# A change to a kernel

A Trainium2 kernel in raw Bass. Each change is traced through the code before it is run; then its result is given, and at the end why.

## The inputs

From the reference program:

~~~python
D_MODEL = 1024
BATCH = 1
SEQ = 256
DEPTH = 2
CHUNK = 64
N_MIXERS = 2
N_SSM_LAYERS = (DEPTH + N_MIXERS - 1) // N_MIXERS
N_ATTN_LAYERS = DEPTH // N_MIXERS
SSM_GROUP = 16
SSM_GROUPS = D_MODEL // SSM_GROUP
SSM_STATE = 64
DT_MIN = 1e-3
DT_MAX = 1e-1
DIFF_HEAD_DIM = 64
DIFF_HEADS = D_MODEL // (2 * DIFF_HEAD_DIM)
V_HEAD_DIM = 2 * DIFF_HEAD_DIM
ROPE_THETA = 10000.0
Q_BLOCK = 128
N_EXPERT_GROUPS = 4
EXPERTS_PER_GROUP = 8
TOP_K = 2
D_EXPERT = D_MODEL // 4
EPS = 1e-6
kernel_name = "hybrid_s5_diffattn_hiermoe_stream"
_drawn_inputs = setup_inputs
def setup_inputs(seed: int = 0) -> dict:
    key = jax.random.key(seed)
    ks = jax.random.split(key, 32)
    f32 = jnp.float32
    def nrm(k, shape, scale):
        return jax.random.normal(k, shape, f32) * scale
    NA, NB, L = N_SSM_LAYERS, N_ATTN_LAYERS, DEPTH
    G, P, HG = SSM_GROUPS, SSM_STATE, SSM_GROUP
    NG, NE, F = N_EXPERT_GROUPS, EXPERTS_PER_GROUP, D_EXPERT
    D = D_MODEL
    n_idx = jnp.arange(P, dtype=f32)
    return {
        'x': nrm(ks[0], (BATCH, SEQ, D), 1.0),
        'norm_mix_g': 1.0 + nrm(ks[1], (L, D), 0.02),
        'norm_ffn_g': 1.0 + nrm(ks[2], (L, D), 0.02),
        'final_norm_g': 1.0 + nrm(ks[3], (D,), 0.02),
        'ssm_w_in': nrm(ks[4], (NA, D, D), D ** -0.5),
        'ssm_lam_re': -0.5 + nrm(ks[5], (NA, G, P), 0.01),
        'ssm_lam_im': math.pi * n_idx + nrm(ks[6], (NA, G, P), 0.01),
        'ssm_log_dt': jax.random.uniform(ks[7], (NA, G), f32, math.log(DT_MIN), math.log(DT_MAX)),
        'ssm_b_re': nrm(ks[8], (NA, G, P, HG), (0.5 / HG) ** 0.5),
        'ssm_b_im': nrm(ks[9], (NA, G, P, HG), (0.5 / HG) ** 0.5),
        'ssm_c_re': nrm(ks[10], (NA, G, HG, P), (0.5 / P) ** 0.5),
        'ssm_c_im': nrm(ks[11], (NA, G, HG, P), (0.5 / P) ** 0.5),
        'ssm_d': nrm(ks[12], (NA, D), 1.0),
        'ssm_w_glu': nrm(ks[13], (NA, D, 2 * D), D ** -0.5),
        'attn_w_qkv': nrm(ks[14], (NB, D, 3 * D), D ** -0.5),
        'attn_lambda_q1': nrm(ks[15], (NB, DIFF_HEAD_DIM), 0.1),
        'attn_lambda_k1': nrm(ks[16], (NB, DIFF_HEAD_DIM), 0.1),
        'attn_lambda_q2': nrm(ks[17], (NB, DIFF_HEAD_DIM), 0.1),
        'attn_lambda_k2': nrm(ks[18], (NB, DIFF_HEAD_DIM), 0.1),
        'attn_subln_g': 1.0 + nrm(ks[19], (NB, V_HEAD_DIM), 0.02),
        'attn_w_o': nrm(ks[20], (NB, D, D), D ** -0.5),
        'moe_w_router_group': nrm(ks[21], (L, D, NG), D ** -0.5),
        'moe_b_router_group': nrm(ks[22], (L, NG), 0.01),
        'moe_w_router_expert': nrm(ks[23], (L, D, NG, NE), D ** -0.5),
        'moe_b_router_expert': nrm(ks[24], (L, NG, NE), 0.01),
        'moe_w_gate': nrm(ks[25], (L, NG, NE, D, F), D ** -0.5),
        'moe_w_up': nrm(ks[26], (L, NG, NE, D, F), D ** -0.5),
        'moe_w_down': nrm(ks[27], (L, NG, NE, F, D), F ** -0.5),
    }
def setup_inputs(seed=0):
    import zlib
    import numpy as np
    out = dict(_drawn_inputs(seed))
    spreads = {}
    factors = {'final_norm_g': 3.013, 'ssm_lam_re': 8.0, 'attn_subln_g': 3.108}
    for name, (base, spread) in spreads.items():
        noise = np.random.default_rng([zlib.crc32(name.encode()), seed]).standard_normal(out[name].shape)
        drawn = base * np.exp(spread * noise) if base else spread * noise
        out[name] = __import__('jax').numpy.asarray(drawn.astype(out[name].dtype))
    for name, factor in factors.items():
        out[name] = (out[name] * factor).astype(out[name].dtype)
    return out
~~~

## The kernel

This version passes the check below. Parts that the changes do not touch are left out, as marked.

~~~python
import math
from contextlib import ExitStack
import numpy as np
import concourse.bass as bass
from concourse import mybir
F32 = mybir.dt.float32
I32 = mybir.dt.int32
BF16 = mybir.dt.bfloat16
ALU = mybir.AluOpType
ACT = mybir.ActivationFunctionType
AX = mybir.AxisListType
P = 128
D = 1024
T = 256
TT = T // P
KD = D // P
EPS = 1e-6
SB = 4
M = T // SB
PAIRS = 32
PC = 32
OCT = 8
SEG = 8
# ... lines 24 to 29 left out
NQ = E // QE
# ... lines 31 to 36 left out
LATE = 8
# ... lines 38 to 50 left out
def slot_plan():
    dense = range(6 * NQ, 6 * NQ + 16)
    order, used, plan = [(s, None) for s in TURNS] + [(LATE, None)], list(DENSE), []
    for i in range(2 * 6 * NQ + 8):
        at = next(n for n, (s, _) in enumerate(order) if not (s == LATE and i in dense))
        if i == 6 * NQ + 16:
            at = next(n for n, (s, _) in enumerate(order) if s == LATE)
# ... lines 58 to 74 left out
    for tt in range(TT):
# ... lines 76 to 80 left out
def spread(ap, axis, n):
    a = ap.unsqueeze(axis)
    shape = list(a.shape)
    shape[axis] = n
    return a.to_broadcast(shape)
def build(nc, a, out):
    with ExitStack() as ctx:
# ... lines 88 to 90 left out
        def sem(name):
            return ctx.enter_context(nc.semaphore(name))
# ... lines 93 to 103 left out
        ps = ctx.enter_context(nc.psum_tensor("ps", [P, 8, 512], F32))
        ident = con[:, C_ID:C_ID + P]
        before = con[:, C_BEFORE:C_BEFORE + P]
        ones = con[:, C_ONES:C_ONES + P]
        def part(off, n):
# ... lines 109 to 115 stand in the diff
        sc2 = part(o, 64).rearrange("p (i r) -> p i r", i=2)
        o += 64
        dcol = part(o, 8)
        o += 8
        act_y = part(o, 1024).rearrange("p (b s n) -> p b s n", b=2, s=SB)
        bb0 = part(o, 1024)
        o += 1024
        skip = part(o, 256).rearrange("p (q c) -> p q c", q=KD)
        o += 256
        drep = part(o, 128)
        o += 128
        assert o <= 18400
        U4 = gains[:].rearrange("p a n -> p (a n)").rearrange("p (r m) -> p r m", r=PAIRS)
        gT = xr[:].rearrange("p a k q -> p (a k q)").rearrange("p (c t) -> p c t", c=KD)
        bb1 = xr[:, 1, :, :].rearrange("p k q -> p (k q)")
        BB = [v.rearrange("p (r c) -> p r c", r=PAIRS) for v in (bb0, bb1)]
        pre = ring[:, 3:6, :].rearrange("p u n -> p (u n)")
        first_of, second_of = pre[:, 0:4096], ring[:, 2, :]
        W1 = [v[:, 0:2048].rearrange("p (i r j c) -> p i r j c", i=2, r=OCT, j=SB) for v in (first_of, second_of)]
        W1T = [v[:, 2048:4096].rearrange("p (i r c) -> p i r c", i=2, r=OCT) for v in (first_of, second_of)]
        Bn = pre[:, 4096:5120].rearrange("p (i r c) -> p i r c", i=2, r=PAIRS)
        mu = pre[:, 4096:4864].rearrange("p (i n r) -> p i n r", i=3, n=SEG)
        Bb = pre[:, 5120:6144].rearrange("p (i r c) -> p i r c", i=2, r=PAIRS)
        Cn = pre[:, 6144:7168].rearrange("p (i c s) -> p i c s", i=2, c=KD)
        Cc = pre[:, 7168:8192].rearrange("p (i r c) -> p i r c", i=2, r=PAIRS)
        Cb = pre[:, 8192:10240].rearrange("p (i r c) -> p i r c", i=2, r=PAIRS)
        t1 = pre[:, 10240:10752]
        lam = pre[0:32, 11264:12288].rearrange("p (n c) -> p n c", c=P)
        lam2 = work[0:32, 12352:13376].rearrange("p (n c) -> p n c", c=P)
        t3 = xr[:, 0, 0:4, :].rearrange("p k q -> p (k q)")
        t4 = xr[:, 0, 4:8, :].rearrange("p k q -> p (k q)")
        scanP, scanQ = (hT[:, 4 * n:4 * n + 4, :].rearrange("p k t -> p (k t)") for n in range(2))
        powers_ps = ps[:, 6, 0:480].rearrange("p (i j r) -> p i j r", i=3, j=5)
        second_ps = ps[:, 7, :]
# ... lines 150 to 155 stand in the diff
        sel = part(o, 128).bitcast(BF16).rearrange("p (a s) -> p a s", a=TT)
        o += 128
        scw = part(o, 256).rearrange("p (a s) -> p a s", a=TT)
        o += 256
        sil = part(o, 256)
# ... lines 161 to 194 left out
        at = part(9216, 512)
# ... lines 196 to 200 left out
        Pb = xr[:].rearrange("p a k q -> p a (k q)").rearrange("p b (i n) -> p b i n", i=2)
        atT = gains[:, 0, :].rearrange("p (b n) -> p b n", b=2)
# ... lines 203 to 208 stand in the diff
        out_done = sem("out_done")
        dstep, pstep = sem("dve_steps"), sem("pool_steps")
        squares, var_ready, root_ready, normed = (sem(n) for n in ("squares", "var_ready", "root_ready", "normed"))
        hT_psum, hT_ready = sem("hT_psum"), sem("hT_ready")
# ... lines 213 to 219 stand in the diff
        part_ready, rest_ready = sem("part_ready"), sem("rest_ready")
        k_done, k_ready, f_ready, v_done, v_kept_x = (sem(n) for n in ("k_done", "k_ready", "f_ready", "v_done", "v_kept_x"))
        bbar_ready, block_b, pow_ready = sem("bbar_ready"), sem("block_b"), sem("pow_ready")
        state = sem("state")
        y_done, gelu_ready, g_turned, g_ready = (sem(n) for n in ("y_done", "gelu_ready", "g_turned", "g_ready"))
        glu_done, sig_ready, glu_prod = sem("glu_done"), sem("sig_ready"), sem("glu_prod")
        logits_turned, logits_kept = sem("logits_turned"), sem("logits_kept")
        logits_done, gate_sub, gate_exp, mask_ready, pos_done, cum_ready = (
            sem(n) for n in ("logits_done", "gate_sub", "gate_exp", "mask_ready", "pos_done", "cum_ready"))
        sel_ready, scw_ready, gathered, xg_ready = (sem(n) for n in ("sel_ready", "scw_ready", "gathered", "xg_ready"))
        gate_done, gu_done, sil_ready, hid_ready, turned = (
            sem(n) for n in ("gate_done", "gu_done", "sil_ready", "hid_ready", "turned"))
        down_done, y0_ready, y1_ready, scat0, scat1 = (
            sem(n) for n in ("down_done", "y0_ready", "y1_ready", "scat0", "scat1"))
        back_ready, x_new = sem("back_ready"), sem("x_new")
        qkv_done, qkv_kept, v_kept, qk_turned, qkT_ready = (
            sem(n) for n in ("qkv_done", "qkv_kept", "v_kept", "qk_turned", "qkT_ready"))
        lam_sum, lam_exp = sem("lam_sum"), sem("lam_exp")
        scores_done, peak_ready, exp_ready, att_ready, att_turned, attT_ready, av_done = (
            sem(n) for n in ("scores_done", "peak_ready", "exp_ready", "att_ready", "att_turned", "attT_ready", "av_done"))
        osq, ovar, oroot, o_ready, o_turned, oT_ready, wo_done = (
            sem(n) for n in ("osq", "ovar", "oroot", "o_ready", "o_turned", "oT_ready", "wo_done"))
        final_ready = sem("final_ready")
        places = [ring[:, u, :] for u in range(UNITS)] + [part(10208, UNIT), part(10208 + UNIT, UNIT), part(6112, UNIT)]
        win = [v.rearrange("p (k n) -> p k n", k=KD) for v in places]
# ... lines 245 to 260 left out
            return eng.value_load(cum[l][0:1, NQ + q + 1:NQ + q + 2], min_val=1, max_val=MOST)
        def first_item(eng, l):
            return 0 if l == 0 else eng.value_load(cum[0][0:1, 2 * NQ:2 * NQ + 1], min_val=1, max_val=MOST) + 1
        def stack(copy, b, n):
            quad, j = n // 4, n % 4
# ... lines 266 to 271 stand in the diff
            sp.dma_start(x[:], a["x"].rearrange("b (a p) d -> p (b a) d", p=P)).then_inc(s_x, 16)
            sp.dma_start(con[:], a["con"]).then_inc(s_con, 16)
            def columns(i, w, c0, kp):
                u = i if i < UNITS else slot_of(i)
                src = w.rearrange("(p k) n -> p k n" if kp else "(k p) n -> p k n", k=KD)
                sp.dma_start(win[u], src[:, :, c0:c0 + 512]).then_inc(landed[u], 16)
            sp.dma_start(gains[:, 0, :], a["norm_mix_g"][0].partition_broadcast(P)).then_inc(s_gain0, 16)
            columns(0, a["ssm_w_in"][0], 0, True)
            for i, n in enumerate(("re", "im")):
                sp.dma_start(Bn[:, i, :, :], a["ssm_b_" + n][0].rearrange("(r g) p h -> (g p) r h", g=2)).then_inc(s_bc, 16)
                sp.dma_start(Cn[:, i, :, :], a["ssm_c_" + n][0].rearrange("(c g) h p -> (g h) c p", g=8)).then_inc(s_bc, 16)
            columns(1, a["ssm_w_in"][0], 512, True)
            for l in range(2):
                sp.dma_start(wr[:, l, :, 0:NG], a["moe_w_router_group"][l].rearrange("(p k) n -> p k n", k=KD)).then_inc(s_router, 16)
                sp.dma_start(wr[:, l, :, NG:], a["moe_w_router_expert"][l].rearrange("(p k) g e -> p k (g e)", k=KD)).then_inc(s_router, 16)
                sp.dma_start(rb[:, l, 0:NG], a["moe_b_router_group"][l].partition_broadcast(P)).then_inc(s_router, 16)
                sp.dma_start(rb[:, l, NG:], a["moe_b_router_expert"][l].rearrange("g e -> (g e)").partition_broadcast(P)).then_inc(s_router, 16)
            def whole(l, q, j):
# ... lines 290 to 294 left out
                src = w[e0:e0 + 2, :].rearrange("e (p n) -> p e n", p=P)
                sp.dma_start(places[slot_of(i)].rearrange("p (e n) -> p e n", e=2), src).then_inc(here, 16)
            def glu(half, c):
                u = GLU_AT[half][c]
                src = a["ssm_w_glu"][0].rearrange("(k p) n -> p k n", k=KD)
                c0 = 1024 * half + 512 * c
                sp.dma_start(win[u], src[:, :, c0:c0 + 512]).then_inc(landed[u], 16)
            sp.wait_ge(u_done, 4)
            glu(0, 0)
            sp.wait_ge(u_done, 8)
            glu(1, 0)
            sp.wait_ge(v_done, 8)
            glu(0, 1)
            glu(1, 1)
            sp.wait_ge(k_done, 4)
            sp.wait_ge(w2_ready, 4)
            sp.wait_ge(state, 4)
            whole(0, 0, 0)
            whole(0, 0, 1)
# ... lines 314 to 320 stand in the diff
            whole(0, 1, 0)
            whole(0, 1, 1)
            through = {}
            def freed(i):
# ... lines 325 to 327 left out
                if 6 * NQ <= last < 6 * NQ + 8:
                    c = last - 6 * NQ
                    if c < 6:
                        sp.wait_ge(qkv_done, 7 + c)
                    else:
                        sp.wait_ge(wo_done, c - 3)
                    return
                at = last if last < 6 * NQ else last - 6 * NQ - 8
                l, q, j = int(last > 6 * NQ), at // 6, at % 6
                if (l, q) not in through:
                    sp.wait_ge(cum_ready, l + 1)
                    through[l, q] = passes_through(sp, l, q)
                if j < 2:
                    sp.wait_ge(gate_done, through[l, q])
# ... lines 342 to 354 left out
            for i in range(6 * NQ):
                freed(unit(1, 0, i))
                if i == 8:
                    sp.wait_ge(wo_done, 4)
                whole(1, i // 6, i % 6)
            for tt in range(TT):
                sp.wait_ge(final_ready, tt + 1)
                sp.dma_start(out[0, tt * P:(tt + 1) * P, :], xr[:, tt, :, :].rearrange("p k q -> p (k q)")).then_inc(out_done, 16)
            sp.wait_ge(out_done, 32)
        @block.gpsimd
        def _(pool):
            def gain(i, src):
                pool.dma_start(gains[:, i % 2, :], src.partition_broadcast(P)).then_inc(s_gain, 16)
# ... lines 368 to 370 left out
            def clear(v, pieces):
                n = v.shape[1] // pieces
                for k in range(pieces):
                    ins = pool.memset(v[:, n * k:n * k + n], 0.0)
                ins.then_inc(cleared, 1)
            clear(first_of[:, 0:2048], 2)
# ... lines 377 to 386 stand in the diff
            n = 0
            for o in range(PAIRS // OCT):
                pr = slice(OCT * o, OCT * o + OCT)
                pw = lambda i: spread(Pw[:, i, 1:5, pr].rearrange("p j r -> p r j"), 3, 16)
                cc = lambda i: spread(Cc[:, i, pr, :], 2, SB)
                for i in range(2):
                    pool.tensor_tensor(v4(t3), pw(0 if i == 0 else 2), cc(0), ALU.mult).then_inc(pstep, 1)
                    pool_link(pool.tensor_tensor(v4(t4), pw(1 if i == 0 else 0), cc(1), ALU.mult), n + 2)
                    for g in range(2):
                        h = slice(64 * g, 64 * g + 64)
                        dst = W2[h, i, pr, :].rearrange("p r (s c) -> p r s c", s=SB)[:, :, :, 16 * g:16 * g + 16]
# ... lines 398 to 402 left out
                pool.sem_inc(w2_ready, 1)
            clear(part(0, 4096), 4)
            pool.wait_ge(y_done, 4)
# ... lines 406 to 411 left out
            for i, g in ((2, a["norm_mix_g"][1]), (3, a["norm_ffn_g"][1]), (4, a["final_norm_g"])):
                pool.wait_ge(s_gain, 16 * (i - 1))
                pool.wait_ge(normed, 2 * (i - 1))
                if i == 4:
                    pool.wait_ge(mixed, 8)
# ... lines 417 to 420 left out
        def _(act):
            def dma(dst, src, s):
                act.dma_start(dst, src).then_inc(s, 16)
# ... lines 424 to 430 stand in the diff
            def norm(i, added, first, both):
                if i > 0:
                    act.activation(small[:, 40:41], con[:, C_TURN:C_TURN + 1], ACT.Sqrt)
                for tt in range(TT):
                    if i in (2, 4):
                        if tt == 0:
                            act.wait_ge(scat1, first)
                        elif i == 2:
                            act.wait_ge(x_new, 1)
                        square(tt, total_S[tt])
                    else:
                        act.wait_ge(added, both if tt else first)
                        square(tt, x[:, tt, :])
                act.wait_ge(var_ready, i + 1)
                act.activation(small[:, 12:14], small[:, 10:12], ACT.Sqrt).then_inc(root_ready, 1)
                if i < 4:
                    act.wait_ge(hT_psum, i + 1)
# ... lines 448 to 454 stand in the diff
            act.wait_ge(s_x, 16)
            for tt in range(TT):
# ... lines 457 to 463 left out
            for b in range(4):
                act.copy(hT[:, 2 * b:2 * b + 2, :].rearrange("p k t -> p (k t)"), ps[:, b, :]).then_inc(hT_ready, 1)
            act.wait_ge(c_psum, 1)
            for i in range(2):
                act.copy(Cc[:, i, :, :].rearrange("p r c -> p (r c)"), ps[:, 4 + i, :]).then_inc(c_ready, 1)
            act.wait_ge(cleared, 2)
# ... lines 470 to 475 left out
            act.wait_ge(cleared, 6)
            for i in range(2):
                for g in range(2):
                    h = slice(64 * g, 64 * g + 64)
                    act.copy(BB[i][h, :, 16 * g:16 * g + 16], Bb[h, i, :, :]).then_inc(block_b, 1)
            def first(o):
# ... lines 482 to 485 left out
                for i in range(2):
                    act.copy(W1[o % 2][:, i, :, 0, :], BB[i][:, OCT * o:OCT * o + OCT, :]).then_inc(w1_first, 1)
            def keep_w1T(o, i):
                act.wait_ge(w1_turned, 2 * o + i + 1)
                if o >= 2:
# ... lines 491 to 509 stand in the diff
                act.wait_ge(u_done, 2 * b + 2)
                for n in ns:
                    stack(act.copy, b, n).then_inc(u4_ready, 1)
            first(0)
            first(1)
            act.wait_ge(normed, 2)
# ... lines 516 to 522 left out
            keep_w1T(1, 1)
# ... lines 524 to 533 stand in the diff
            own(0)
            own(1)
            def gelu(o):
                act.wait_ge(y_done, o + 1)
                if o >= 2:
                    act.wait_ge(g_turned, o - 1)
                act.activation(act_y[:, o % 2, :, :].rearrange("p s (r c) -> p r s c", r=4),
# ... lines 541 to 548 stand in the diff
            keep_g(0)
            keep_g(1)
            gelu(2)
# ... lines 552 to 562 stand in the diff
                act.copy(parts[0], xr[:]).then_inc(part_ready, 1)
# ... lines 564 to 567 left out
                for i in range(2):
                    act.wait_ge(rest_ready, 2 * l + i + 1)
                    act.copy(parts[i + 1], xr[:]).then_inc(part_ready, 1)
                act.wait_ge(cum_ready, l + 1)
                act.wait_ge(gathered, 2 * first_item(act, l) + 2)
                act.copy(xg[:, 4:8, :].rearrange("p k s -> p (k s)"), ps[:, 5, :]).then_inc(xg_ready, 1)
                for q in range(NQ):
                    n0, passes = passes_of(act, l, q)
                    with act.Fori(0, passes) as p:
# ... lines 577 to 582 left out
                        act.copy(turned_both, ps[:, 7, :]).then_inc(back_ready, 1)
                        act.wait_ge(gathered, 2 * n + 2 * l + 4)
                        act.copy(xg[:, 4:8, :].rearrange("p k s -> p (k s)"), ps[:, 5, :]).then_inc(xg_ready, 1)
# ... lines 586 to 592 stand in the diff
            dma(subg, a["attn_subln_g"][0].partition_broadcast(P), s_att)
            norm(2, scat1, total + 1, total + 1)
            act.wait_ge(lam_sum, 1)
            act.activation(asm[:, 2:4], asm[:, 0:2], ACT.Exp).then_inc(lam_exp, 1)
            def keep_v(tt):
                for c in range(4, 6):
                    act.wait_ge(qkv_done, 6 * tt + c + 1)
                    act.copy(vv[:, tt, 512 * c - 2048:512 * c - 1536], ps[:, c if tt == 0 else c % 2, :]).then_inc(v_kept, 1)
# ... lines 601 to 665 left out
        def _(dve):
            count = [0]
            def link(ins):
                count[0] += 1
                ins.then_inc(dstep, 1)
                dve.wait_ge(dstep, count[0])
            TTo, TS, STT, RED = dve.tensor_tensor, dve.tensor_scalar, dve.scalar_tensor_tensor, dve.tensor_reduce
            def norm(i):
                dve.wait_ge(squares, 2 * i + 2)
                TS(small[:, 10:12], small[:, 8:10], 1.0 / D, EPS, ALU.mult, ALU.add).then_inc(var_ready, 1)
                dve.wait_ge(root_ready, i + 1)
                link(dve.reciprocal(small[:, 14:16], small[:, 12:14]))
                if i == 0:
                    dve.wait_ge(s_gain0, 16)
                else:
                    dve.wait_ge(s_gain, 16 * i)
                for tt in range(TT):
                    if i < 4:
                        STT(xr[:, tt, :, :], x[:, tt, :].rearrange("p (q k) -> p k q", k=KD), small[:, 14 + tt:15 + tt],
                            gains[:, i % 2, :].rearrange("p (q k) -> p k q", k=KD), ALU.mult, ALU.mult).then_inc(normed, 1)
                    else:
# ... lines 687 to 692 stand in the diff
            dtb = spread(small[0:32, 2:4], 2, 64)
# ... lines 694 to 709 left out
            dve.sem_inc(arg_ready, 1)
# ... lines 711 to 718 left out
            for tt in range(TT):
                STT(xr[:, tt, :, :], x[:, tt, :].rearrange("p (q k) -> p k q", k=KD), small[:, 14 + tt:15 + tt],
                    gains[:, 0, :].rearrange("p (q k) -> p k q", k=KD), ALU.mult, ALU.mult).then_inc(normed, 1)
# ... lines 722 to 734 left out
            dve.sem_inc(lam_ready, 1)
# ... lines 736 to 742 stand in the diff
            link(dve.tensor_copy(dcol, ps[:, 3, 192:200]))
            def cmul(dst, n, v, w):
# ... lines 745 to 757 left out
            dve.sem_inc(pow_ready, 1)
# ... lines 759 to 765 left out
            dve.sem_inc(bbar_ready, 1)
            TTo(skip, spread(con[:, C_SKIP:C_SKIP + PC], 1, KD), spread(dcol, 2, PC), ALU.mult)
            v3 = lambda v: v[:, 0:OCT * 48].rearrange("p (r j c) -> p r j c", r=OCT, j=3)
            dve.wait_ge(cleared, 4)
            def weights(o):
                pr = slice(OCT * o, OCT * o + OCT)
                pw = lambda i: spread(powers_ps[:, i, 1:4, pr].rearrange("p j r -> p r j"), 3, 16)
                bb = lambda i: spread(Bb[:, i, pr, :], 2, 3)
                if o >= 2:
                    dve.wait_ge(w1_turned, 2 * o - 2)
                for i in range(2):
                    TTo(v3(t1), pw(0), bb(i), ALU.mult)
                    link(TTo(v3(second_ps), pw(1), bb(1 - i), ALU.mult))
                    for g in range(2):
                        h = slice(64 * g, 64 * g + 64)
                        ins = TTo(W1[o % 2][h, i, :, 1:4, 16 * g:16 * g + 16], v3(t1)[h], v3(second_ps)[h],
                                  ALU.add if i else ALU.subtract)
                        if g == 0:
                            ins.then_inc(dstep, 1)
                            count[0] += 1
                    link(ins)
# ... lines 787 to 857 stand in the diff
                link(TTo(tmp, v, spread(best, 2, n), ALU.is_equal))
                link(STT(tmp, tmp, -16.0, spread(con[:, C_SLOT:C_SLOT + n], 1, TT), ALU.mult, ALU.add))
                link(RED(least, tmp, AX.X, ALU.min))
                link(TTo(dst, tmp, spread(least, 2, n), ALU.is_equal))
            def moe(l):
# ... lines 863 to 870 left out
                TTo(r(8, 4), gl, spread(c2(0), 2, NG), ALU.subtract).then_inc(gate_sub, 1)
# ... lines 872 to 999 left out
            def rotate(tt, c):
# ... lines 1001 to 1008 left out
                src = ps[:, c if tt == 0 else c % 2, :].rearrange("p (h n) -> p h n", h=8)
# ... lines 1010 to 1087 left out
        def _(pe):
            mm = pe.matmul
            def turn(i):
                for tt in range(TT):
                    pe.wait_ge(normed, 2 * i + 1 + tt)
# ... lines 1093 to 1096 left out
            for first in (turned, down_done, scat0, scat1):
                pe.sem_inc(first, 1)
            pe.wait_ge(s_con, 16)
            turn(0)
            def inputs(c):
# ... lines 1102 to 1105 left out
                for k in range(KD):
# ... lines 1107 to 1110 left out
                    ins = mm(ps[:, c // 2, 256 * (c % 2):256 * (c % 2) + 256], win[c // 4][:, k, P * (c % 4):P * (c % 4) + P],
                             hT[:, k, :], start=(k == 0), stop=(k == KD - 1))
# ... lines 1113 to 1118 stand in the diff
                pe.wait_ge(s_bc, 64)
                idg = ident.rearrange("p (r g h) -> p r g h", g=2, h=16)
                for i in range(2):
                    for q in range(KD):
                        for g in range(2):
                            ins = mm(ps[64 * g:64 * g + 64, 4 + i, 64 * q:64 * q + 64], Cn[:, i, q, :], idg[:, :, g, :],
                                     start=True, stop=True)
                ins.then_inc(c_psum, 1)
            def turn_w1(o, i):
                if i == 0:
# ... lines 1129 to 1138 stand in the diff
                    ins = pe.transpose(ps[:, (6 if late else 4) + r // 4, P * (r % 4):P * (r % 4) + P],
                                       W1[o % 2][:, i, r, :, :].rearrange("p j c -> p (j c)"), ident)
                ins.then_inc(w1_turned, 1)
            def drive(o):
                pe.wait_ge(w1T_ready, 4 * o + 4)
                pe.wait_ge(u4_ready, 64)
                if o >= 2:
                    pe.wait_ge(v_kept_x, 2 * o - 2)
                for r in range(OCT):
                    for i in range(2):
                        ins = mm(ps[:, 2 * (o % 2) + r // 4, P * (r % 4) + 64 * i:P * (r % 4) + 64 * i + 64], W1T[o % 2][:, i, r, :],
                                 U4[:, OCT * o + r, :], start=True, stop=True)
                    if r % 4 == 3:
                        ins.then_inc(v_done, 1)
            def taps(o):
# ... lines 1154 to 1167 stand in the diff
            turn_params()
            for c in range(1, 4):
# ... lines 1170 to 1178 left out
            turn_w1(2, 0)
            turn_w1(2, 1)
# ... lines 1181 to 1204 stand in the diff
                pe.wait_ge(gelu_ready, o + 1)
                for i in range(SB):
                    ins = pe.transpose(ps[:, o, P * i:P * i + P], act_y[:, o % 2, i, :], ident)
                ins.then_inc(g_turned, 1)
# ... lines 1209 to 1221 stand in the diff
            y(0)
# ... lines 1223 to 1240 stand in the diff
                for k in range(KD):
                    if k % 2 == 0:
                        pe.wait_ge(hT_ready, 8 * l + 5 + k // 2)
                    ins = mm(ps[0:NG + E, 4, 0:T], wr[:, l, k, :], hT[:, k, :], start=(k == 0), stop=(k == KD - 1))
# ... lines 1245 to 1254 left out
                mm(ps[:, 5, 192:224], ones, msk[:, 1, :], start=False, stop=True).then_inc(pos_done, 1)
# ... lines 1256 to 1288 left out
                for q in range(NQ):
                    n0, passes = passes_of(pe, l, q)
                    with pe.Fori(0, passes) as p:
# ... lines 1292 to 1309 left out
                        for half, (y_here, scat) in enumerate(((y0_ready, scat0), (y1_ready, scat1))):
                            pe.wait_ge(y_here, n + 1)
                            for tt in range(TT):
                                ins = mm(ps[:, 2 * tt + half, :], swT[:, P * tt:P * tt + P],
                                         yy[:, 512 * half:512 * half + 512], start=False, stop=True, skip_group_check=True)
# ... lines 1315 to 1321 stand in the diff
            turn(1)
            moe(0)
# ... lines 1324 to 1464 left out
~~~

## The check

Each version is built for the chip and then run in the instruction-level simulator with its race detector on. The run must end, and the outputs must be finite and agree with the reference within bounds. A version can fail by a data race, a semaphore race, a deadlock, NaN or inf, wrong values, a read of memory that it has not written, or a refusal by the build. The simulator fills memory that was never written with NaN and refuses most reads of bytes that still belong to an earlier tile. The race detector takes semaphore waits and drains, with what follows from them, as order. Queue order serves between TensorE's matmuls and transposes, except in the row-tile case below; on another engine it does not order a compute instruction's write after an earlier compute instruction's read, whatever the distance. It also counts as data races, when nothing orders them, two engines on one PSUM bank and 32-partition quadrant, reads included; two matmuls from different row tiles of one tiling mode into one bank and quadrant; and two Pool instructions in which different Q7 cores both read or both write the same 16 partitions, the cores being counted from each operand's start partition. A wait on an engine's compute instruction covers its earlier compute instructions. Most reads of SBUF or PSUM bytes last written under another tensor's name are refused, padding included.

## Change 1, to the kernel above

~~~diff
--- before.py
+++ after.py
@@ -109,7 +109,7 @@
             return work[:, off:off + n]
         Fw = part(0, 4096).rearrange("p (r c) -> p r c", r=PAIRS)
         W2 = part(4096, 8192).rearrange("p (i r c) -> p i r c", i=2, r=PAIRS)
-        X = part(12288, 64 * M).rearrange("p (i r m) -> p i r m", i=2, r=PAIRS)
+        X = part(12288, 64 * M).rearrange("p (i l r h) -> p i l r h", i=2, l=SEG, r=PAIRS)
         o = 12288 + 64 * M
         Pw = part(o, 3 * 5 * PAIRS).rearrange("p (i j r) -> p i j r", i=3, j=5)
         o += 480
@@ -150,6 +150,8 @@
         lam_ps = ps[:, 3, 0:128].rearrange("p (n r) -> p n r", n=4)
         sig = part(0, 1024).rearrange("p (n c) -> p n c", n=2)
         GLU_AT = ((0, 3), (1, 2))
+        GLU_OUT = (4, 6, 0, 4)
+        GLU_ORDER = (0, 2, 1, 3)
         o = 0
         xg = part(o, 1024).rearrange("p (k s) -> p k s", k=KD)
         o += 1024
@@ -203,6 +205,7 @@
         groups = [(0, 0, 4, 4, 6, 7, 0), (0, 4, 4, 4, 6, 7, 0),
                   (1, 0, 2, 0, 4, 6, 0), (1, 2, 2, 2, 4, 6, 256), (1, 4, 2, 0, 4, 7, 0), (1, 6, 2, 2, 4, 7, 256)]
         exps = [8, 16, 20, 24, 28, 32]
+        s_d = sem("d_in")
         s_con, s_x, s_lam, s_bc, s_router, s_gain0, s_gain, s_att = (
             sem(n) for n in ("con_in", "x_in", "lam_in", "bc_in", "router_in", "gain0_in", "gain_in", "att_in"))
         landed = [sem(f"landed{u}") for u in range(SLOTN)]
@@ -213,7 +216,7 @@
         mixed = sem("mixed")
         dt_ready, er_ready, arg_ready, sin_ready = (sem(n) for n in ("dt_ready", "er_ready", "arg_ready", "sin_ready"))
         lam_ready, lam_psum, c_psum, c_ready = (sem(n) for n in ("lam_ready", "lam_psum", "c_psum", "c_ready"))
-        cleared = sem("cleared")
+        cleared, half_clear = sem("cleared"), sem("half_clear")
         u_done, u4_ready = sem("u_done"), sem("u4_ready")
         w1_ready, w1_first, w2_ready, w1_turned, w1T_ready = (
             sem(n) for n in ("w1_ready", "w1_first", "w2_ready", "w1_turned", "w1T_ready"))
@@ -266,6 +269,13 @@
             ups = ps[:, b, :].rearrange("p (c m s) -> p c m s", c=2, s=SB)
             dst = U4[32 * j:32 * j + 32, :, :].rearrange("p (c a) m -> p c a m", a=4)[:, 2 * b:2 * b + 2, quad, :]
             return copy(dst, ups[32 * quad:32 * quad + 32, :, :, SB - 1 - j])
+        def inputs_kept(copy, o, b):
+            src = ps[:, 2 * (o % 2) + b, :].rearrange("p (r i h l) -> p i r h l", r=4, i=2, l=SEG)
+            pr = slice(OCT * o + 4 * b, OCT * o + 4 * b + 4)
+            for i in range(2):
+                copy(X[:, i, 0, pr, 1:SEG], src[:, i, :, 0:SEG - 1, SEG - 1])
+                ins = copy(X[:, i, 1:SEG, pr, :].rearrange("p l r h -> p r h l"), src[:, i, :, :, 0:SEG - 1])
+            return ins
         block = ctx.enter_context(nc.Block())
         @block.sync
         def _(sp):
@@ -314,7 +324,7 @@
             sp.wait_ge(g_turned, 4)
             whole(0, 0, 2)
             whole(0, 0, 3)
-            sp.wait_ge(glu_done, 2)
+            sp.wait_ge(glu_done, 3)
             whole(0, 0, 4)
             whole(0, 0, 5)
             sp.wait_ge(glu_done, 4)
@@ -377,10 +387,12 @@
             clear(pre[:, 8192:10240], 2)
             clear(bb0, 1)
             clear(second_of[:, 0:2048], 2)
-            clear(part(4096, 8192), 8)
+            pool.wait_ge(normed, 2)
+            clear(part(8192, 4096), 4)
             pool.wait_ge(hT_psum, 1)
             clear(bb1, 1)
             pool.wait_ge(cleared, 6)
+            pool.wait_ge(half_clear, 1)
             pool.wait_ge(pow_ready, 1)
             pool.wait_ge(c_ready, 2)
             v4 = lambda v: v.rearrange("p (r j c) -> p r j c", r=OCT, j=SB)
@@ -424,7 +436,7 @@
             dma(lam[:, 0, :], a["ssm_lam_re"][0].rearrange("(r g) p -> r (g p)", g=2), s_lam)
             dma(lam[:, 1, :], a["ssm_lam_im"][0].rearrange("(r g) p -> r (g p)", g=2), s_lam)
             dma(small[0:32, 0:2], a["ssm_log_dt"][0].rearrange("(r g) -> r g", g=2), s_lam)
-            dma(drep[0:8, :], a["ssm_d"][0].rearrange("(c p) -> c p", p=P), s_lam)
+            dma(drep[0:8, :], a["ssm_d"][0].rearrange("(c p) -> c p", p=P), s_d)
             def square(tt, src):
                 act.activation(xr[:, tt, :, :].rearrange("p k q -> p (k q)"), src, ACT.Square,
                                accum_out=small[:, 8 + tt:9 + tt]).then_inc(squares, 1)
@@ -448,7 +460,7 @@
                     for b in range(4):
                         act.copy(hT[:, 2 * b:2 * b + 2, :].rearrange("p k t -> p (k t)"),
                                  ps[:, (4 if i else 0) + b, :]).then_inc(hT_ready, 1)
-            act.wait_ge(s_lam, 64)
+            act.wait_ge(s_lam, 48)
             act.activation(small[0:32, 2:4], small[0:32, 0:2], ACT.Exp).then_inc(dt_ready, 1)
             act.wait_ge(er_ready, 1)
             act.activation(lam[:, 4, :], lam[:, 2, :], ACT.Exp).then_inc(sin_ready, 1)
@@ -491,19 +503,18 @@
                     act.wait_ge(v_done, 2 * o - 2)
                 for b in range(2):
                     act.copy(W1T[o % 2][:, i, 4 * b:4 * b + 4, :].rearrange("p r c -> p (r c)"),
-                             ps[:, (6 if (o, i) in ((2, 1), (3, 1)) else 4) + b, :]).then_inc(w1T_ready, 1)
+                             ps[:, (6 if (o, i) == (2, 1) else 4) + b, :]).then_inc(w1T_ready, 1)
             def keep_x(o):
                 for b in range(2):
                     act.wait_ge(v_done, 2 * o + b + 1)
-                    act.copy(X[:, :, OCT * o + 4 * b:OCT * o + 4 * b + 4, 1:M].rearrange("p i r m -> p r i m"),
-                             ps[:, 2 * (o % 2) + b, :].rearrange("p (r i m) -> p r i m", r=4, i=2)[:, :, :, 0:M - 1]).then_inc(v_kept_x, 1)
+                    inputs_kept(act.copy, o, b).then_inc(v_kept_x, 1)
             def own(half):
                 act.wait_ge(k_ready, half + 1)
                 if half == 0:
                     act.wait_ge(cleared, 7)
                 for j in range(SB):
                     for r in range(4):
-                        kps = ps[32 * r:32 * r + 32, 4 + half, :].rearrange("p (q n) -> p q n", q=KD // 2)
+                        kps = ps[32 * r:32 * r + 32, 6 + half, :].rearrange("p (q n) -> p q n", q=KD // 2)
                         dst = Fw[32 * j:32 * j + 32, 16 * half:16 * half + 16, :].rearrange("p (q a) n -> p q a n", a=4)
                         act.copy(dst[:, :, r, 32 * (3 - j):P], kps[:, :, 0:32 * (j + 1)]).then_inc(f_ready, 1)
             def stack_by(b, ns):
@@ -524,10 +535,8 @@
             first(3)
             stack_by(3, range(8, 16))
             keep_w1T(2, 0)
-            keep_x(0)
             keep_w1T(2, 1)
             keep_w1T(3, 0)
-            keep_x(1)
             keep_w1T(3, 1)
             keep_x(2)
             keep_x(3)
@@ -541,8 +550,10 @@
                                ps[:, o, :].rearrange("p (r s c) -> p r s c", r=4, s=SB), ACT.Gelu_apprx_tanh).then_inc(gelu_ready, 1)
             def keep_g(o):
                 act.wait_ge(g_turned, o + 1)
-                act.copy(gT[:, 2 * o:2 * o + 2, :].rearrange("p c (m s) -> p c s m", s=SB),
-                         ps[:, o, :].rearrange("p (s c m) -> p c s m", s=SB, c=2)).then_inc(g_ready, 1)
+                for c in range(2):
+                    ins = act.copy(gT[:, 2 * o + c, :].rearrange("p (h l s) -> p s l h", h=SEG, s=SB),
+                                   ps[:, o, :].rearrange("p (s c l h) -> p c s l h", s=SB, c=2, l=SEG)[:, c])
+                ins.then_inc(g_ready, 1)
             act.wait_ge(w2_ready, 4)
             gelu(0)
             gelu(1)
@@ -552,11 +563,11 @@
             keep_g(2)
             gelu(3)
             keep_g(3)
-            for n in range(4):
-                act.wait_ge(glu_done, n + 1)
-                if n >= 1:
-                    act.wait_ge(mixed, n)
-                act.activation(sig[:, 0, :], ps[:, 5 + 2 * (n % 2), :], ACT.Sigmoid).then_inc(sig_ready, 1)
+            for turn_no, n in enumerate(GLU_ORDER):
+                act.wait_ge(glu_done, turn_no + 1)
+                if turn_no >= 1:
+                    act.wait_ge(mixed, turn_no)
+                act.activation(sig[:, 0, :], ps[:, GLU_OUT[n] + 1, :], ACT.Sigmoid).then_inc(sig_ready, 1)
             def moe(l):
                 act.wait_ge(logits_turned, l + 1)
                 act.copy(lgT[0:NG + E, :], ps[0:NG + E, 4, 0:T]).then_inc(logits_kept, 1)
@@ -586,7 +597,7 @@
                         act.wait_ge(down_done, 2 * n + 3)
                         act.copy(yy[:, 512:1024], ps[:, 7, :]).then_inc(y1_ready, 1)
                 return passes_through(act, l)
-            norm(1, mixed, 3, 4)
+            norm(1, mixed, 2, 4)
             total = moe(0)
             for n, name in enumerate(("q1", "k1", "q2", "k2")):
                 dma(lam4[:, n, :], a["attn_lambda_" + name][0].partition_broadcast(P), s_att)
@@ -687,6 +698,9 @@
                         STT(xr[:, tt, :, :].rearrange("p k q -> p (k q)"), total_S[tt], small[:, 14 + tt:15 + tt],
                             gains[:, i % 2, :], ALU.mult, ALU.mult).then_inc(final_ready, 1)
             dve.sem_inc(hid_ready, 1)
+            for k in range(4):
+                ins = dve.memset(part(4096 + 1024 * k, 1024), 0.0)
+            ins.then_inc(half_clear, 1)
             L = lambda n: lam[:, n, :]
             V = lambda n: lam2[:, n, :]
             dve.wait_ge(dt_ready, 1)
@@ -736,7 +750,7 @@
             dve.wait_ge(lam_psum, 5)
             dve.memset(Pw[:, 0, 0, :], 1.0)
             dve.memset(Pw[:, 1:3, 0, :], 0.0)
-            dve.memset(X[:].rearrange("p i r m -> p (i r) m")[:, :, 0:1], 0.0)
+            dve.memset(X[:, :, 0, :, 0:1], 0.0)
             dve.tensor_copy(Pw[:, 0, 1, :], lam_ps[:, 0, :])
             dve.tensor_copy(Pw[:, 1, 1, :], lam_ps[:, 1, :])
             dve.tensor_copy(sc2[:], lam_ps[:, 2:4, :])
@@ -787,71 +801,75 @@
                 dve.sem_inc(w1_ready, 1)
             weights(0)
             weights(1)
+            weights(2)
+            weights(3)
+            dve.wait_ge(u_done, 8)
+            for n in range(8):
+                stack(dve.tensor_copy, 3, n).then_inc(u4_ready, 1)
             link(dve.tensor_copy(mu[:, 0:2, 0, :], Pw[:, 0:2, 4, :]))
             powers(mu, 1, 1, 0, 0)
             powers(mu, 2, 2, 1, 0)
             powers(mu, 4, 4, 3, 0)
             link(TS(mu[:, 2, :, :], mu[:, 1, :, :], -1.0, None, ALU.mult))
-            weights(2)
-            weights(3)
-            dve.wait_ge(u_done, 8)
-            for n in range(8):
-                stack(dve.tensor_copy, 3, n).then_inc(u4_ready, 1)
+            for o in range(2):
+                for b in range(2):
+                    dve.wait_ge(v_done, 2 * o + b + 1)
+                    link(inputs_kept(dve.tensor_copy, o, b))
+                    dve.sem_inc(v_kept_x, 1)
             def advance(dst, src, P_, Q_, by):
                 TTo(P_, src, by(0), ALU.mult)
                 TTo(Q_[:, 0], src[:, 1], by(2)[:, 0], ALU.mult)
                 link(TTo(Q_[:, 1], src[:, 0], by(1)[:, 0], ALU.mult))
                 link(TTo(dst, dst, P_, ALU.add))
                 link(TTo(dst, dst, Q_, ALU.add))
+            def skips(half):
+                dve.wait_ge(k_done, 2 * half + 2)
+                taps = ps[:, 6 + half, :].rearrange("p (q n) -> p q n", q=KD // 2)[:, :, 0:PC]
+                TTo(taps, taps, skip[:, 4 * half:4 * half + 4, :], ALU.add).then_inc(k_ready, 1)
             def local_states(half):
                 rs = slice(16 * half, 16 * half + 16)
-                seg = X[:, :, rs, :].rearrange("p i r (h l) -> p i r h l", l=SEG)
                 tmp = [v[:, 0:256].rearrange("p (i r h) -> p i r h", i=2, r=16) for v in (scanP, scanQ)]
-                dve.wait_ge(v_kept_x, 4 * half + 4)
+                if half:
+                    dve.wait_ge(v_kept_x, 8)
                 for l in range(1, SEG):
                     n = SEG if l < SEG - 1 else SEG - 1
-                    dst = seg[:, :, :, :, l + 1] if l < SEG - 1 else seg[:, :, :, 1:SEG, 0]
+                    dst = X[:, :, l + 1, rs, :] if l < SEG - 1 else X[:, :, 0, rs, 1:SEG]
                     by = lambda i: spread(spread(mu[:, i, 0, rs], 1, 2), 3, n)
-                    advance(dst, seg[:, :, :, 0:n, l], tmp[0][:, :, :, 0:n], tmp[1][:, :, :, 0:n], by)
+                    advance(dst, X[:, :, l, rs, 0:n], tmp[0][:, :, :, 0:n], tmp[1][:, :, :, 0:n], by)
+                    if l == 4 and half == 0:
+                        skips(0)
             def carries(half):
                 rs = slice(16 * half, 16 * half + 16)
-                at = lambda h: X[:, :, rs, SEG * h]
+                at = lambda h: X[:, :, 0, rs, h]
                 tmp = [v[:, 0:32].rearrange("p (i r) -> p i r", i=2) for v in (scanP, scanQ)]
                 for h in range(1, SEG - 1):
                     advance(at(h + 1), at(h), tmp[0], tmp[1], lambda i: spread(mu[:, i, SEG - 1, rs], 1, 2))
             def carried(o):
                 pr = slice(OCT * o, OCT * o + OCT)
-                seg = X[:, :, pr, :].rearrange("p i r (h l) -> p i r h l", l=SEG)
                 flat = hT[:].rearrange("p k t -> p (k t)")
                 n = 2 * OCT * SEG * (SEG - 1)
-                tmp = [flat[:, n * k:n * k + n].rearrange("p (i r h l) -> p i r h l", i=2, r=OCT, h=SEG) for k in range(2)]
-                by = lambda i: spread(mu[:, i, 0:SEG - 1, pr].rearrange("p n r -> p r n"), 2, SEG)
-                start = lambda i: spread(seg[:, i, :, :, 0], 3, SEG - 1)
+                tmp = [flat[:, n * k:n * k + n].rearrange("p (i l r h) -> p i l r h", i=2, l=SEG - 1, r=OCT) for k in range(2)]
+                by = lambda i: spread(mu[:, i, 0:SEG - 1, pr], 3, SEG)
+                start = lambda i: spread(X[:, i, 0, pr, :], 1, SEG - 1)
                 for i in range(2):
                     TTo(tmp[0][:, i], start(i), by(0), ALU.mult)
                     ins = TTo(tmp[1][:, i], start(1 - i), by(1 if i else 2), ALU.mult)
                 link(ins)
-                dst = X[:, :, pr, :].rearrange("p i r (h l) -> p i (r h) l", l=SEG)[:, :, :, 1:SEG]
+                dst = X[:, :, 1:SEG, pr, :].rearrange("p i l r h -> p i l (r h)")
                 for v in tmp:
-                    link(TTo(dst, dst, v.rearrange("p i r h l -> p i (r h) l"), ALU.add))
+                    link(TTo(dst, dst, v.rearrange("p i l r h -> p i l (r h)"), ALU.add))
                 dve.sem_inc(state, 1)
-            def skips(half):
-                dve.wait_ge(k_done, 2 * half + 2)
-                taps = ps[:, 4 + half, :].rearrange("p (q n) -> p q n", q=KD // 2)[:, :, 0:PC]
-                TTo(taps, taps, skip[:, 4 * half:4 * half + 4, :], ALU.add).then_inc(k_ready, 1)
             for half in range(2):
                 local_states(half)
                 if half == 0:
-                    skips(0)
+                    skips(1)
                 carries(half)
-                if half == 0:
-                    skips(1)
                 carried(2 * half)
                 carried(2 * half + 1)
-            for n in range(4):
+            for turn_no, n in enumerate(GLU_ORDER):
                 tt, c = n % 2, n // 2
-                dve.wait_ge(sig_ready, n + 1)
-                link(TTo(sig[:, 1, :], ps[:, 4 + 2 * (n % 2), :], sig[:, 0, :], ALU.mult))
+                dve.wait_ge(sig_ready, turn_no + 1)
+                link(TTo(sig[:, 1, :], ps[:, GLU_OUT[n], :], sig[:, 0, :], ALU.mult))
                 TTo(x[:, tt, 512 * c:512 * c + 512], x[:, tt, 512 * c:512 * c + 512], sig[:, 1, :], ALU.add).then_inc(mixed, 1)
             def first_best(dst, v, n, best, tmp, least):
                 link(RED(best, v, AX.X, ALU.max))
@@ -1113,6 +1131,7 @@
                 ins.then_inc(u_done, 1)
             def turn_params():
                 pe.wait_ge(lam_ready, 1)
+                pe.wait_ge(s_d, 16)
                 for n in range(4):
                     pe.transpose(lam_ps[:, n, :], lam2[:, n + 1, :], ident[0:32, 0:32]).then_inc(lam_psum, 1)
                 pe.transpose(ps[:, 3, 192:200], drep[0:8, :], ident[0:8, 0:8]).then_inc(lam_psum, 1)
@@ -1129,10 +1148,10 @@
                     pe.wait_ge(w1_ready, o + 1)
                     pe.wait_ge(w1_first, 2 * o + 2)
                     pe.wait_ge(c_ready, 6)
-                late = (o, i) in ((2, 1), (3, 1))
+                late = (o, i) == (2, 1)
                 if late:
                     pe.wait_ge(w1_ready, 4)
-                done = {(0, 1): 2, (1, 0): 4, (1, 1): 6, (2, 0): 8, (3, 0): 10, (3, 1): 12}
+                done = {(0, 1): 2, (1, 0): 4, (1, 1): 6, (2, 0): 8, (3, 0): 10, (3, 1): 14}
                 if (o, i) in done:
                     pe.wait_ge(w1T_ready, done[o, i])
                 for r in range(OCT):
@@ -1154,14 +1173,14 @@
                 pe.wait_ge(w2_ready, o + 1)
                 if o == 0:
                     pe.wait_ge(block_b, 4)
-                    pe.wait_ge(w1T_ready, 14)
+                    pe.wait_ge(w1T_ready, 12)
                 for r in range(OCT):
                     pair = OCT * o + r
                     q = slice(32 * (pair % 4), 32 * (pair % 4) + 32)
                     at0 = P * (pair // 4 % 4)
                     for lo, hi, tap in ((0, PC, Cb), (PC, P, W2)):
                         for i in range(2):
-                            ins = mm(ps[q, 4 + pair // 16, at0 + lo:at0 + hi], BB[i][:, pair, :], tap[:, i, pair, 0:hi - lo],
+                            ins = mm(ps[q, 6 + pair // 16, at0 + lo:at0 + hi], BB[i][:, pair, :], tap[:, i, pair, 0:hi - lo],
                                      start=(i == 0), stop=(i == 1))
                 ins.then_inc(k_done, 1)
             inputs(0)
@@ -1181,24 +1200,26 @@
             drive(0)
             drive(1)
             turn_w1(3, 0)
+            drive(2)
             turn_w1(3, 1)
-            drive(2)
+            taps(0)
+            taps(1)
             drive(3)
-            for o in range(4):
-                taps(o)
+            taps(2)
+            taps(3)
             def y(o):
                 def rows(r):
                     h = r // 4
                     return ps[64 * h:64 * h + 64, o, P * (r % 4):P * (r % 4) + P]
                 pe.wait_ge(f_ready, 16 if o < 2 else 32)
                 for r in range(OCT):
-                    mm(rows(r), U4[:, OCT * o + r, :], Fw[:, OCT * o + r, :], start=(r % 4 == 0), stop=False, skip_group_check=True)
+                    mm(rows(r), U4[:, OCT * o + r, :].rearrange("p (h l) -> p l h", l=SEG), Fw[:, OCT * o + r, :], start=(r % 4 == 0), stop=False, skip_group_check=True)
                 pe.wait_ge(state, o + 1)
                 if o < 2:
                     pe.wait_ge(v_kept_x, 8)
                 for r in range(OCT):
                     for i in range(2):
-                        ins = mm(rows(r), X[:, i, OCT * o + r, :], W2[:, i, OCT * o + r, :], start=False, stop=(i == 1),
+                        ins = mm(rows(r), X[:, i, :, OCT * o + r, :], W2[:, i, OCT * o + r, :], start=False, stop=(i == 1),
                                  skip_group_check=True)
                 ins.then_inc(y_done, 1)
             def turn_g(o):
@@ -1209,13 +1230,13 @@
             def glu(n, ks):
                 tt, c = n % 2, n // 2
                 for k in ks:
-                    if n < 2 and k % 2 == 0:
+                    if k % 2 == 0:
                         pe.wait_ge(g_ready, k // 2 + 1)
                     for half in range(2):
                         u = GLU_AT[half][c]
                         if k == 0:
                             pe.wait_ge(landed[u], 16 * DENSE[u])
-                        ins = mm(ps[:, 4 + 2 * (n % 2) + half, :], gT[:, k, tt * P:(tt + 1) * P], win[u][:, k, :],
+                        ins = mm(ps[:, GLU_OUT[n] + half, :], gT[:, k, tt * P:(tt + 1) * P], win[u][:, k, :],
                                  start=(k == 0), stop=(k == KD - 1))
                 if k == KD - 1:
                     ins.then_inc(glu_done, 1)
@@ -1223,18 +1244,18 @@
             y(1)
             turn_g(0)
             turn_g(1)
+            glu(0, range(4))
             pe.wait_ge(f_ready, 32)
-            glu(0, range(4))
             glu(1, range(4))
+            glu(2, range(4))
             y(2)
             y(3)
             turn_g(2)
             turn_g(3)
             glu(0, range(4, KD))
+            glu(2, range(4, KD))
             glu(1, range(4, KD))
             pe.wait_ge(mixed, 1)
-            glu(2, range(KD))
-            pe.wait_ge(mixed, 2)
             glu(3, range(KD))
             def moe(l):
                 pe.wait_ge(s_router, 128)
@@ -1315,7 +1336,7 @@
                             ins.then_inc(scat, 1)
             def residual(l):
                 for tt in range(TT):
-                    pe.wait_ge(mixed, 3 + tt if l == 0 else 8)
+                    pe.wait_ge(mixed, 2 + 2 * tt if l == 0 else 8)
                     for half in range(2):
                         mm(ps[:, 2 * tt + half, :], ident, x[:, tt, 512 * half:512 * half + 512], start=True, stop=True)
             residual(0)
~~~

### Trace

1. Hunks in order.
- `X` becomes `(i l r h)`, same 4096 columns.
- New tables `GLU_OUT`, `GLU_ORDER`; new semaphores `s_d`, `half_clear`.
- New helper `inputs_kept(copy, o, b)`: bank `2*(o%2)+b` into `X`.
- SP: `glu_done` 2 becomes 3.
- Pool: waits `normed` 2, clears only 8192..12287, waits `half_clear`; DVE clears 4096..8191.
- Act: `drep` load on `s_d`, `s_lam` 64 becomes 48; `keep_w1T` uses banks 6,7 only for (2,1); `own` reads bank 6+half; `keep_x(0)` and `keep_x(1)` removed; `keep_g` split by c; sigmoid order and banks; `norm(1, mixed, 2, 4)`.
- DVE: `weights(2)`, `weights(3)` and the stack copies precede the `mu` powers; DVE keeps o=0,1 and increments `v_kept_x`; scan rewritten for the layout; `skips` on bank 6+half and moved; GLU order.
- PE: `s_d` wait; `turn_w1` waits; `taps` to banks 6,7; drives and taps reordered; `y` with permuted stationary operands; `glu` banks and order; `residual` counts.

2. Layout. Is the shift by one kept? State m = 8h+l must hold input m-1. `X[:, i, 0, pr, 1:SEG]` takes `src[:, i, :, 0:SEG-1, SEG-1]`, so (l=0,h) gets (h-1,7). The second copy puts (h,l-1) into l=1..7, with both shapes [P,4,8,7]. The (0,0) entry is zeroed by `X[:, :, 0, :, 0:1]`. `local_states` l=1 updates l=2; l=7 updates l=0, h=1..7, with n=7. `carried` multiplies [P,7,8,8] operands; its two scratch areas take 2*896 = 1792 of `hT`'s 2048 columns. The layout closes.

3. Output permutation. `y` reads U4 as (l h) and X as (l, h), so both matmuls give partition order (l h). After `turn_g` the columns are (s c l h); `keep_g` writes them to (h l s), with t = 4(8h+l)+s. The 64 stationary columns are 8 by 8, with strides in the free dimensions only, so the partition stays in dim 0. This closes.

4. GLU. Outputs: n=0 banks 4,5; n=2 banks 0,1; n=1 banks 6,7; n=3 banks 4,5.
- `glu(2)` at k=2 needs `g_ready` 2, but k=0 already writes bank 0 with `start`. There only `g_ready` 1 is awaited, while bank 1 is written too. Is bank 1 still being read by `keep_g(1)`? PE issues `glu(0, range(4))` first, whose k=2 waits `g_ready` 2; the PE has passed it before `glu(2)`. Closed by that order.
- `glu(1)` on banks 6,7 follows `f_ready` 32, so `own` has read both banks.
- `glu(3)` waits `mixed` 1, which follows the product from bank 4 and the sigmoid from bank 5.
- `mixed` counts n=0,2,1,3: two finish tt=0, four finish tt=1, matching `norm(1, mixed, 2, 4)` and `2 + 2 * tt`. Banks 0,1 are read by n=2's product and sigmoid before `mixed` 2.
- `glu_done` 3 means n=0,2,1: both c=0 products are done, so places 0 and 1 are free. These all close.

5. Clears and loads. `s_lam` now has three increments, 48; `drep`'s transpose waits `s_d` 16. Pool's seven `cleared` counts are unchanged. Pool writes its products into W2 only after `half_clear` 1, and the fourth memset carries that increment, which covers the earlier three. `normed` 2 in norm 0 comes from the initial DVE norm, which precedes `dve.wait_ge(cleared, 4)`. No cycle appears.

6. Turns and taps. `w1T_ready` gains two per turn: (2,0) gives 10, (2,1) 12, (3,0) 14. (3,0) reuses banks 4,5 after 10, (3,1) after 14, and `taps(0)` enters bank 6 after 12. `skips(0)` waits `k_done` 2, so bank 6 is complete while PE writes bank 7. The `mu` powers now run after `w1_ready` 4 opens banks 6,7 to PE; the body of `powers`/`cmul` is left out, so its scratch stays undecided.

7. `v_kept_x`. It was raised by Act alone; now DVE raises it four times (o=0,1) through `dve.sem_inc(v_kept_x, 1)` and Act four times (o=2,3) through `inputs_kept(act.copy, o, b).then_inc(v_kept_x, 1)`. Can a wait be met by the wrong engine's increments?
- `drive(2)` waits `2*2-2` = 2. Act's first increment needs `v_done` 5, which only `drive(2)` gives. So these two are DVE's for o=0; banks 0,1 are free. Closed.
- `drive(3)` waits 4, meaning DVE's o=1 pair has left banks 2,3. Before it PE has issued `drive(2)`, `turn_w1(3, 1)`, `taps(0)` and `taps(1)`. Act, past `keep_w1T(3, 1)`, runs `keep_x(2)`: `v_done` 5 and 6 are met by `drive(2)`, and Act raises `v_kept_x` twice.
- Hence DVE's 2 plus Act's 2 reach 4 with DVE's o=1 copies unfinished.
- The waits of 8 (`local_states(1)`, `y`) need all eight increments and are safe.

8. Does another wait put DVE's o=1 copies before `drive(3)` or before Act's o=2 increments? `drive(3)` also waits `w1T_ready` 16 (Act) and `u4_ready` 64; DVE's `u4_ready` increments precede its keeping loop. `taps(0)` and `taps(1)` wait `w2_ready` (Pool), whose `pow_ready` is DVE work from before `weights`. `w1_ready` 4 is before the loop too. `keep_x(2)` waits only on `v_done`, and `k_ready` is awaited by `own`, after `keep_x(3)`. None of the printed waits orders them. Without that order `drive(3)` may write banks 2,3 while DVE reads them, a bank and quadrant conflict that the Trainium skill's PSUM page says the hardware neither arbitrates nor stalls.

9. On an ordinary run DVE probably copies o=1 while `drive(2)` runs, so values may come out right. The ambiguity remains: the same wait of 4 can be met by increments of either engine, and the two engines' increments are unordered. A deadlock is not found: DVE's o=1 copies need only `drive(1)`, and `skips(1)` needs taps that follow `drive(3)`.

10. Weighing: layout, GLU reordering and clears close. The fault is the shared counter `v_kept_x` at `drive(3)`, met first as a semaphore race; the PSUM overwrite in banks 2,3 is its consequence and possible only on some schedules. The unseen scratch of the `mu` powers is a lesser doubt. Forecast: failure by a semaphore race.

Verdict before the run: it fails with a semaphore race (chance of passing: 17 in 100).

### Result

The version was refused by the build.

~~~text
AssertionError: matmul: the stationary operand (lhsT) lowers to [[2048, 128], [1, 8], [8, 8]], which must be a [K, M] pattern with exactly one free dimension (got 3 dims including the partition dim); slice or rearrange lhsT so its free dims merge (the compiler back end: "RHS AP can only have one free dimension")
  line 1484, in kernel: build(nc, aps, out)
  line 1105, in build: @block.tensor
  line 1243, in _: y(0)
  line 1216, in y: mm(rows(r), U4[:, OCT * o + r, :].rearrange("p (h l) -> p l h", l=SEG), Fw[:, OCT * o + r, :], start=(r % 4 == 0), stop=False, skip_group_check=True)
~~~

## Trying a fix

The build refuses the first matmul of `y(0)`: its stationary operand `U4[...].rearrange("p (h l) -> p l h", l=SEG)` has free patterns [1, 8] and [8, 8] and cannot merge into one. Step 3 wrongly let this close. The next matmul has the same slip: in the changed `X`, `l` steps by 256 and `h` by 1. A repair has to supply 64 columns at one step; `keep_g` here expects them in (l h) order. Here `stack` writes `U4` in that order, so `drive` delivers it and `inputs_kept` reads it, and `X` becomes `(i r l h)`, keeping `h` innermost for the scan. Fixing only `y` cannot merge either pattern in (l h) order. Step 7's hidden fault is mended too: Act waits for DVE's four `v_kept_x` increments before adding its own.

~~~diff
--- before.py
+++ after.py
@@ -110,5 +110,5 @@
         Fw = part(0, 4096).rearrange("p (r c) -> p r c", r=PAIRS)
         W2 = part(4096, 8192).rearrange("p (i r c) -> p i r c", i=2, r=PAIRS)
-        X = part(12288, 64 * M).rearrange("p (i l r h) -> p i l r h", i=2, l=SEG, r=PAIRS)
+        X = part(12288, 64 * M).rearrange("p (i r l h) -> p i r l h", i=2, r=PAIRS, l=SEG)
         o = 12288 + 64 * M
         Pw = part(o, 3 * 5 * PAIRS).rearrange("p (i j r) -> p i j r", i=3, j=5)
@@ -267,13 +267,13 @@
         def stack(copy, b, n):
             quad, j = n // 4, n % 4
-            ups = ps[:, b, :].rearrange("p (c m s) -> p c m s", c=2, s=SB)
+            ups = ps[:, b, :].rearrange("p (c h l s) -> p c h l s", c=2, l=SEG, s=SB)
             dst = U4[32 * j:32 * j + 32, :, :].rearrange("p (c a) m -> p c a m", a=4)[:, 2 * b:2 * b + 2, quad, :]
-            return copy(dst, ups[32 * quad:32 * quad + 32, :, :, SB - 1 - j])
+            return copy(dst.rearrange("p c (l h) -> p c h l", l=SEG), ups[32 * quad:32 * quad + 32, :, :, :, SB - 1 - j])
         def inputs_kept(copy, o, b):
-            src = ps[:, 2 * (o % 2) + b, :].rearrange("p (r i h l) -> p i r h l", r=4, i=2, l=SEG)
+            src = ps[:, 2 * (o % 2) + b, :].rearrange("p (r i l h) -> p i r l h", r=4, i=2, l=SEG)
             pr = slice(OCT * o + 4 * b, OCT * o + 4 * b + 4)
             for i in range(2):
-                copy(X[:, i, 0, pr, 1:SEG], src[:, i, :, 0:SEG - 1, SEG - 1])
-                ins = copy(X[:, i, 1:SEG, pr, :].rearrange("p l r h -> p r h l"), src[:, i, :, :, 0:SEG - 1])
+                copy(X[:, i, pr, 0, 1:SEG], src[:, i, :, SEG - 1, 0:SEG - 1])
+                ins = copy(X[:, i, pr, 1:SEG, :], src[:, i, :, 0:SEG - 1, :])
             return ins
         block = ctx.enter_context(nc.Block())
@@ -506,4 +506,6 @@
                              ps[:, (6 if (o, i) == (2, 1) else 4) + b, :]).then_inc(w1T_ready, 1)
             def keep_x(o):
+                if o == 2:
+                    act.wait_ge(v_kept_x, 4)
                 for b in range(2):
                     act.wait_ge(v_done, 2 * o + b + 1)
@@ -751,5 +753,5 @@
             dve.memset(Pw[:, 0, 0, :], 1.0)
             dve.memset(Pw[:, 1:3, 0, :], 0.0)
-            dve.memset(X[:, :, 0, :, 0:1], 0.0)
+            dve.memset(X[:, :, :, 0, 0:1], 0.0)
             dve.tensor_copy(Pw[:, 0, 1, :], lam_ps[:, 0, :])
             dve.tensor_copy(Pw[:, 1, 1, :], lam_ps[:, 1, :])
@@ -834,12 +836,12 @@
                 for l in range(1, SEG):
                     n = SEG if l < SEG - 1 else SEG - 1
-                    dst = X[:, :, l + 1, rs, :] if l < SEG - 1 else X[:, :, 0, rs, 1:SEG]
+                    dst = X[:, :, rs, l + 1, :] if l < SEG - 1 else X[:, :, rs, 0, 1:SEG]
                     by = lambda i: spread(spread(mu[:, i, 0, rs], 1, 2), 3, n)
-                    advance(dst, X[:, :, l, rs, 0:n], tmp[0][:, :, :, 0:n], tmp[1][:, :, :, 0:n], by)
+                    advance(dst, X[:, :, rs, l, 0:n], tmp[0][:, :, :, 0:n], tmp[1][:, :, :, 0:n], by)
                     if l == 4 and half == 0:
                         skips(0)
             def carries(half):
                 rs = slice(16 * half, 16 * half + 16)
-                at = lambda h: X[:, :, 0, rs, h]
+                at = lambda h: X[:, :, rs, 0, h]
                 tmp = [v[:, 0:32].rearrange("p (i r) -> p i r", i=2) for v in (scanP, scanQ)]
                 for h in range(1, SEG - 1):
@@ -849,14 +851,14 @@
                 flat = hT[:].rearrange("p k t -> p (k t)")
                 n = 2 * OCT * SEG * (SEG - 1)
-                tmp = [flat[:, n * k:n * k + n].rearrange("p (i l r h) -> p i l r h", i=2, l=SEG - 1, r=OCT) for k in range(2)]
-                by = lambda i: spread(mu[:, i, 0:SEG - 1, pr], 3, SEG)
-                start = lambda i: spread(X[:, i, 0, pr, :], 1, SEG - 1)
+                tmp = [flat[:, n * k:n * k + n].rearrange("p (i r l h) -> p i r l h", i=2, r=OCT, l=SEG - 1) for k in range(2)]
+                by = lambda i: spread(mu[:, i, 0:SEG - 1, pr].rearrange("p n r -> p r n"), 3, SEG)
+                start = lambda i: spread(X[:, i, pr, 0, :], 2, SEG - 1)
                 for i in range(2):
                     TTo(tmp[0][:, i], start(i), by(0), ALU.mult)
                     ins = TTo(tmp[1][:, i], start(1 - i), by(1 if i else 2), ALU.mult)
                 link(ins)
-                dst = X[:, :, 1:SEG, pr, :].rearrange("p i l r h -> p i l (r h)")
+                dst = X[:, :, pr, 1:SEG, :].rearrange("p i r l h -> p i r (l h)")
                 for v in tmp:
-                    link(TTo(dst, dst, v.rearrange("p i l r h -> p i l (r h)"), ALU.add))
+                    link(TTo(dst, dst, v.rearrange("p i r l h -> p i r (l h)"), ALU.add))
                 dve.sem_inc(state, 1)
             for half in range(2):
@@ -1214,5 +1216,5 @@
                 pe.wait_ge(f_ready, 16 if o < 2 else 32)
                 for r in range(OCT):
-                    mm(rows(r), U4[:, OCT * o + r, :].rearrange("p (h l) -> p l h", l=SEG), Fw[:, OCT * o + r, :], start=(r % 4 == 0), stop=False, skip_group_check=True)
+                    mm(rows(r), U4[:, OCT * o + r, :], Fw[:, OCT * o + r, :], start=(r % 4 == 0), stop=False, skip_group_check=True)
                 pe.wait_ge(state, o + 1)
                 if o < 2:
@@ -1220,5 +1222,5 @@
                 for r in range(OCT):
                     for i in range(2):
-                        ins = mm(rows(r), X[:, i, :, OCT * o + r, :], W2[:, i, OCT * o + r, :], start=False, stop=(i == 1),
+                        ins = mm(rows(r), X[:, i, OCT * o + r, :, :].rearrange("p l h -> p (l h)"), W2[:, i, OCT * o + r, :], start=False, stop=(i == 1),
                                  skip_group_check=True)
                 ins.then_inc(y_done, 1)
~~~

Both stationary operands of `y` become 64 columns at step 1, in the same (l h) order that `keep_g` expects. Space is unchanged, and each rewritten copy has at most three free dimensions. The added wait on Act needs only DVE's copies of o=0 and o=1, which need `drive(1)`, so no cycle arises. The main risk is the scratch of the moved `mu` powers in left-out lines, and other ordering faults hidden by the build refusal. Chance of passing: 66 in 100.

The patched version passed the check.

The run confirms the re-laid operands and the rest of the version under this check; the patched version was not run on a chip. The patch cures the build fault. The Act wait was not tested alone, so step 7's race is not proven by a run. It gives up `l` outside `r` in `X`, and any overlap of Act's o=2 copies with DVE's o=1 copies. A separate counter for Act, waited on in `local_states(1)` and `y`, would keep that overlap.

## Why change 1 failed

The rule comes from the message: a matmul's stationary operand must be a `[K, M]` pattern with exactly one free dimension. Before the change, `y` took the plain slices `U4[:, OCT * o + r, :]` and `X[:, i, OCT * o + r, :]`, whose columns lay contiguous in m, so each had one free dimension whatever the scan did with `X` elsewhere.

On a chip. The build refuses this version, so no program exists and nothing reaches a chip.

The trace in hindsight. Step 3 saw that the 64 stationary columns "are 8 by 8, with strides in the free dimensions only, so the partition stays in dim 0" and closed there. That settles the partition only; it leaves open how many free dimensions a stationary operand may have. Writing out step and count for both operands would have shown two dimensions that do not merge. Step 10 repeats the slip where it says that the layout closes.

Steps 7 to 10 named the shared `v_kept_x` as the first failure. By the printed lines that hazard stands: at `drive(3)` two DVE and two Act increments can make 4. The build stopped before any check of it, so it was not run. In the patched version Act waits for DVE's four increments before it adds its own. Every increment that the waits of 2 and 4 do not count is then ordered after those that they do count, which is safe.

To carry over. When a change permutes or re-lays the stationary operand of a matmul, write out its step and count pairs and check that the free dimensions merge into one; keeping the partition in dim 0 is not enough.
